# A change to a kernel

A Trainium2 kernel in raw Bass. Each change is traced through the code before it is run; then its result is given, and at the end why.

## The inputs

From the reference program:

~~~python
D_MODEL = 1024
BATCH = 1
SEQ = 512
DEPTH = 4
CHUNK = 64
N_META = 16
N_MIXERS = 3
N_POOL_LAYERS = (DEPTH + 2) // 3
N_DIFF_LAYERS = (DEPTH + 1) // 3
N_CONV_LAYERS = DEPTH // 3
POOL_WINDOWS = (2, 4, 8, 16)
POOL_GROUP = D_MODEL // len(POOL_WINDOWS)
DA_HEADS = 8
DA_HEAD_DIM = D_MODEL // (2 * DA_HEADS)
Q_BLOCK = 128
REL_BUCKETS = 32
REL_MAX_DIST = 128
CONV_WIDTH = 31
FFN_HIDDEN = ((8 * D_MODEL + 3 * 256 - 1) // (3 * 256)) * 256
RMS_EPS = 1e-6
LN_EPS = 1e-5
SUBLN_EPS = 1e-5
kernel_name = 'hybrid_pool_diffattn_conformer_trunk'
_drawn_inputs = setup_inputs
def setup_inputs(seed: int = 0) -> dict:
    key = jax.random.key(seed)
    ks = jax.random.split(key, 32)
    D, F = D_MODEL, FFN_HIDDEN
    return {
        'x': _normal(ks[0], (BATCH, SEQ, D), 1.0),
        'meta_tokens': _normal(ks[1], (N_META, D), 1.0),
        'norm_mix_g': 1.0 + _normal(ks[2], (DEPTH, D), 0.05),
        'norm_ffn_g': 1.0 + _normal(ks[3], (DEPTH, D), 0.05),
        'final_norm_g': 1.0 + _normal(ks[4], (D,), 0.05),
        'rel_bias_table': _normal(ks[5], (REL_BUCKETS, DA_HEADS), 0.5),
        'pool_w': _normal(ks[6], (N_POOL_LAYERS, len(POOL_WINDOWS), POOL_GROUP, POOL_GROUP), POOL_GROUP ** -0.5),
        'pool_b': _normal(ks[7], (N_POOL_LAYERS, D), 0.02),
        'pool_scale': 0.5 + _normal(ks[8], (N_POOL_LAYERS, D), 0.05),
        'attn_w_qkv': _normal(ks[9], (N_DIFF_LAYERS, D, 3 * D), D ** -0.5),
        'attn_w_o': _normal(ks[10], (N_DIFF_LAYERS, D, D), D ** -0.5),
        'attn_lambda_q1': _normal(ks[11], (N_DIFF_LAYERS, DA_HEAD_DIM), 0.1),
        'attn_lambda_k1': _normal(ks[12], (N_DIFF_LAYERS, DA_HEAD_DIM), 0.1),
        'attn_lambda_q2': _normal(ks[13], (N_DIFF_LAYERS, DA_HEAD_DIM), 0.1),
        'attn_lambda_k2': _normal(ks[14], (N_DIFF_LAYERS, DA_HEAD_DIM), 0.1),
        'attn_subln_g': 1.0 + _normal(ks[15], (N_DIFF_LAYERS, 2 * DA_HEAD_DIM), 0.05),
        'conv_w_in': _normal(ks[16], (N_CONV_LAYERS, D, 2 * D), D ** -0.5),
        'conv_b_in': _normal(ks[17], (N_CONV_LAYERS, 2 * D), 0.02),
        'conv_dw_w': _normal(ks[18], (N_CONV_LAYERS, CONV_WIDTH, D), CONV_WIDTH ** -0.5),
        'conv_dw_b': _normal(ks[19], (N_CONV_LAYERS, D), 0.02),
        'conv_ln_g': 1.0 + _normal(ks[20], (N_CONV_LAYERS, D), 0.05),
        'conv_ln_b': _normal(ks[21], (N_CONV_LAYERS, D), 0.02),
        'conv_w_out': _normal(ks[22], (N_CONV_LAYERS, D, D), D ** -0.5),
        'conv_b_out': _normal(ks[23], (N_CONV_LAYERS, D), 0.02),
        'ffn_w_gate': _normal(ks[24], (DEPTH, D, F), D ** -0.5),
        'ffn_w_up': _normal(ks[25], (DEPTH, D, F), D ** -0.5),
        'ffn_w_down': _normal(ks[26], (DEPTH, F, D), F ** -0.5),
    }
def setup_inputs(seed=0):
    import zlib
    import numpy as np
    out = dict(_drawn_inputs(seed))
    spreads = {}
    factors = {'conv_b_in': 6.062, 'conv_dw_b': 3.624, 'conv_ln_b': 6.416, 'conv_b_out': 4.35}
    for name, (base, spread) in spreads.items():
        noise = np.random.default_rng([zlib.crc32(name.encode()), seed]).standard_normal(out[name].shape)
        drawn = base * np.exp(spread * noise) if base else spread * noise
        out[name] = __import__('jax').numpy.asarray(drawn.astype(out[name].dtype))
    for name, factor in factors.items():
        out[name] = (out[name] * factor).astype(out[name].dtype)
    return out
~~~

## The kernel

This version passes the check below. Parts that the changes do not touch are left out, as marked.

~~~python
import itertools
import math
from contextlib import ExitStack
import numpy as np
import concourse.bass as bass
from concourse import mybir
F32 = mybir.dt.float32
F32R = mybir.dt.float32r
I32 = mybir.dt.int32
ALU = mybir.AluOpType
ACT = mybir.ActivationFunctionType
ds = bass.ds
P = 128
D = 1024
# ... lines 15 to 18 left out
NB = D // P
# ... lines 20 to 46 left out
QT = SEQ // P
RMS_EPS, LN_EPS, SUBLN_EPS = 1e-6, 1e-5, 1e-5
# ... lines 49 to 82 left out
ROWS = 50
# ... lines 84 to 138 left out
class Memory:
    def __init__(self, nc, ctx):
# ... lines 141 to 158 left out
        self.tok_x = new("tok_x", [P, 8])
        self.tok_r = new("tok_r", [P, 8])
        self.tok_t = new("tok_t", [P, 8])
        self.row_parts = new("row_parts", [P, 2 * QT])
# ... lines 163 to 168 left out
        self.z_hi = new("z_hi", [P, TILES, D], F32R)
        z_lo_at = new.offset
        self.z_lo = new("z_lo", [P, TILES, D], F32R)
# ... lines 172 to 177 left out
        self.vec_rows = new("vec_rows", [ROWS, D])
        self.x_rows = new("x_rows", [P, TILES, D])
        new = Placer(nc, z_lo_at, z_lo_at + 4 * TILES * D)
        self.bands_raw = new("bands_raw", [P, 4, LOW0])
        new = Placer(nc, keep, z_lo_at)
        self.row_squares = new("row_squares", [P, TILES, D])
# ... lines 184 to 205 left out
        self.bias = new("bias", [P, HEADS * TOK])
# ... lines 207 to 277 left out
        self.out_rows = new("out_rows", [P, QT, D])
        self.gain_rows = new("gain_rows", [P, D])
        self.out_squares = new("out_squares", [P, D])
class Semaphores:
    def __init__(self, sem):
# ... lines 283 to 298 left out
        self.hi_ready = sem("hi_ready")
        self.lo_ready = sem("lo_ready")
        self.negated = sem("negated")
        self.cv_added = sem("cv_added")
        self.lo_added = [sem(f"lo_added{n}") for n in range(2)]
        self.tile_used = sem("tile_used")
        self.h_ready = sem("h_ready")
        self.sumsq_ready = sem("sumsq_ready")
        self.token_sums = sem("token_sums")
        self.diag_ready = sem("diag_ready")
        self.rstd_sums = sem("rstd_sums")
        self.rstd_ready = sem("rstd_ready")
        self.y_hi_ready = sem("y_hi_ready")
        self.y_ready = sem("y_ready")
        self.gate_ready = sem("gate_ready")
        self.pairs_read = sem("pairs_read")
        self.silu_ready = sem("silu_ready")
        self.hid_ready = sem("hid_ready")
        self.hid_hi_ready = sem("hid_hi_ready")
        self.hidden_ready = sem("hidden_ready")
        self.tok_cleared = sem("tok_cleared")
        self.band_built = sem("band_built")
        self.band_hi_ready = sem("band_hi_ready")
        self.band_ready = sem("band_ready")
        self.bands_out = sem("bands_out")
        self.bands_in = sem("bands_in")
        self.tok_ready = sem("tok_ready")
        self.z_done = sem("z_done")
        self.z_hi_ready = sem("z_hi_ready")
        self.z_ready = sem("z_ready")
        self.h_biased = sem("h_biased")
        self.vec_bias_ready = sem("vec_bias_ready")
        self.pooled = sem("pooled")
        self.bias_cur_ready = sem("bias_cur_ready")
        self.qkv_read = sem("qkv_read")
        self.qk_hi_ready = sem("qk_hi_ready")
        self.qk_ready = sem("qk_ready")
        self.scores_done = sem("scores_done")
        self.scores_read = sem("scores_read")
        self.exps_ready = sem("exps_ready")
        self.weights_ready = sem("weights_ready")
        self.turned = sem("turned")
        self.turned_hi = sem("turned_hi")
        self.turned_lo = sem("turned_lo")
        self.pv_done = sem("pv_done")
        self.o_copied = sem("o_copied")
        self.o_squares = sem("o_squares")
        self.o_guessed = sem("o_guessed")
        self.o_diagonal = sem("o_diagonal")
        self.o_rooted = sem("o_rooted")
        self.om_diagonal = sem("om_diagonal")
        self.o_diag_rest = sem("o_diag_rest")
        self.o_r_split = sem("o_r_split")
        self.ones_rounded = sem("ones_rounded")
        self.o_normed = sem("o_normed")
        self.o_hi_ready = sem("o_hi_ready")
        self.o_lo_ready = sem("o_lo_ready")
        self.qk_meta_copied = sem("qk_meta_copied")
        self.v_meta_copied = sem("v_meta_copied")
        self.om_hi_ready = sem("om_hi_ready")
        self.om_ready = sem("om_ready")
        self.part_added = sem("part_added")
        self.late_done = sem("late_done")
        self.square_ready = sem("square_ready")
        self.square_pairs = sem("square_pairs")
        self.sig_ready = sem("sig_ready")
        self.vec_hi_ready = sem("vec_hi_ready")
        self.vec_lo_ready = sem("vec_lo_ready")
        self.u_ready = sem("u_ready")
        self.u_hi_ready = sem("u_hi_ready")
        self.u_lo_ready = sem("u_lo_ready")
        self.odd_swapped = sem("odd_swapped")
        self.taps_ready = sem("taps_ready")
        self.conv_done = sem("conv_done")
        self.cv_ready = sem("cv_ready")
        self.cv_sums = sem("cv_sums")
        self.cv_centred = sem("cv_centred")
        self.cv_scaled = sem("cv_scaled")
        self.cv_silu_ready = sem("cv_silu_ready")
        self.cv_hi_ready = sem("cv_hi_ready")
# ... lines 379 to 384 stand in the diff
        self.x_made = sem("x_made")
        self.t_hi_ready = sem("t_hi_ready")
        self.t_ready = sem("t_ready")
        self.part_read = sem("part_read")
        self.sums_ready = sem("sums_ready")
        self.op_hi = sem("op_hi")
        self.op_lo = sem("op_lo")
        self.products = sem("products")
        self.snaps = sem("snaps")
        self.c22_ready = sem("c22_ready")
        self.c11_ready = sem("c11_ready")
        self.c21_ready = sem("c21_ready")
        self.silu_parts = sem("silu_parts")
        self.hid_mixed = sem("hid_mixed")
        self.mixed_hi = sem("mixed_hi")
        self.mixed = sem("mixed")
def wait(eng, sem, value):
    if not (isinstance(value, int) and value <= 0):
        eng.wait_ge(sem, value)
def pool_sums(r):
    return sum(x not in SUMS_OF_PAIRS + SUMS_OF_ROWS for x in range(r))
def squares_before(r):
    return NB * sum(x in SUMS_OF_PAIRS + SUMS_OF_SQUARES for x in range(r))
def spreads(r):
    return sum(x < r for x in SPREADS)
def turn_number(h, what):
    if isinstance(h, int) and h == 1:
        return {"v": 0, "w01": 1, "w2": 2}[what]
    if isinstance(h, int) and h == HEADS + 1:
        return 6 * h - 9 + {"w3": 0, "sums": 1, "o": 2}[what]
    return h * 6 + ({"w3": 0, "v": 1, "sums": 2, "w01": 3, "o": 4, "w2": 5}[what] - 9)
def tile_number(h, j):
    if isinstance(h, int):
        order = (0, 1, QT, 2, 3) if h in GROUPS else (0, 1, 2, 3)
        return h * QT + sum(g < h for g in GROUPS) + order.index(j)
    return h * QT + j
def group_of(h):
    return GROUPS.get(h) if isinstance(h, int) else None
def group_cols(h):
    a, b = GROUPS[h]
    return slice(a * META, b * META)
def split_number(h, what):
    if isinstance(h, int) and h == 1:
        return {"v": 0, "w01": 1, "w2": 2}[what]
    return h * 4 + ({"w3": 0, "v": 1, "w01": 2, "w2": 3}[what] - 5)
def proj_banks(h_par, c):
    return 2 * ((h_par + c) % 2)
def tensor_taps(c):
    return LAST_TAPS if isinstance(c, int) and c == NB - 1 else TENSOR_TAPS
def score_parts(j):
    keys = META + (j + 1) * P if j < QT else META
    return [(0, 0, keys)] if keys <= 512 else [(0, 0, 512 - SPILL), (1, 512 - SPILL, keys)]
def trunk(nc, a, out):
    cols, first = plan()
    tiles = len(cols)
    ctx = ExitStack()
    with ctx:
        m = Memory(nc, ctx)
        s = Semaphores(lambda name: ctx.enter_context(nc.semaphore(name)))
        x_in = [ctx.enter_context(nc.semaphore(f"x_in{i}")) for i in range(TILES)]
        raw_in = [ctx.enter_context(nc.semaphore(f"raw_in{i}")) for i in range(SLOTS)]
        ps = ctx.enter_context(nc.psum_tensor("ps", [P, 8, 512], F32))
        rel_once = nc.dram_tensor("rel_once", [HEADS, REL_PITCH], F32, kind="Internal").ap()
        bands_dram = nc.dram_tensor("bands_scratch", [P, 4, BANDS], F32, kind="Internal").ap()
        rel_dram = nc.dram_tensor("rel_scratch", [HEADS, P, REL_PITCH], F32, kind="Internal").ap()
        def vec_col(row, block):
            return m.vec[:, ds(block * ROWS + row, 1)]
        def blk(t, d, t0=0, n=TOK):
            return t[:, ds(d * TOK + t0, n)]
        def halves(ap, half=HALF):
            return ap if half == SEQ else ap.rearrange("p (b n) -> p b n", b=2)
        def banks(b, half):
            return ps[:, b, 0:SEQ] if half == SEQ else ps[:, b:b + 2, 0:half]
        raw_flat = m.w_raw[:, :, :].rearrange("p s c -> p (s c)")
        ring = {"gate": (m.w_hi[:, :, :].rearrange("p s c -> p (s c)"), m.w_lo[:, :, :].rearrange("p s c -> p (s c)")),
                "up": (m.y_hi[:, :], m.y_lo[:, :])}
        def raw_of(kind, c0, c1):
            at = 2 * SLOT * (kind == "up")
            return raw_flat[:, at + c0 * SUB:at + c1 * SUB]
        def x_blocks(low, hw):
# ... lines 465 to 480 left out
        def _(sp):
# ... lines 482 to 510 left out
            def load_pairs(name, w0, w1, n):
                t0 = first[name]
                with sp.Fori(0, n // 2) as i:
                    for c in range(4):
                        free(t0 + c, i, 4)
                        load(t0 + c, i, 4, columns((w0, w1)[c % 2], 0, D, i * (2 * P) + (c // 2) * P), 0, SLOT)
# ... lines 517 to 525 left out
            def load_ffn(layer):
                wg, wu, wd = (a[name][layer] for name in ("ffn_w_gate", "ffn_w_up", "ffn_w_down"))
                part0, down0 = first[f"part{layer}"], first[f"down{layer}"]
                def load_product_pair(i, q):
                    f0 = HEAD_F + 2 * q
                    for slot, (w, f) in enumerate(((wg, f0 + 1), (wg, f0), (wu, f0 + 1), (wu, f0))):
# ... lines 532 to 535 left out
                        load(slot, 0, 4, columns(w, 0, D, i * (4 * P) + f * P), 0, SLOT)
# ... lines 537 to 570 left out
            with sp.Fori(0, HEADS) as i:
                for c, (k0, n, c0) in enumerate(((0, 8, 0), (0, 8, D), (0, 4, 2 * D), (4, 4, 2 * D))):
# ... lines 573 to 580 left out
            for c in range(LATE_TILES):
                free(t0 + NB + c, 0, 0)
                load(t0 + NB + c, 0, 0, w[EARLY * P:D, c * 2 * P:(c + 1) * 2 * P].rearrange("(k p) c -> p k c", p=P), 0, 512)
            load_ffn(1)
            w = a["conv_w_in"][0]
            load_pairs("conv_in", w[:, 0:D], w[:, D:2 * D], NB)
# ... lines 587 to 591 left out
            sp.dma_start(m.gain_rows[:, :], a["final_norm_g"].rearrange("(o n) -> o n", o=1).to_broadcast([P, D]))\
# ... lines 593 to 599 left out
        def _(pool):
            pool.memset(m.vec_rows[:, :], 0.0).then_inc(s.vec_zeroed, 1)
            pool.memset(m.tok_x[:, :], 1.0).then_inc(s.tok_cleared, 1)
# ... lines 603 to 662 left out
            pool.dma_start(m.bias[:, :].rearrange("p (h n) -> p h n", h=HEADS),
# ... lines 664 to 677 left out
            for hd in range(HEADS):
                pool.memset(m.bias[0:CHUNK, hd * TOK + BIAS0 + CHUNK:(hd + 1) * TOK], MASKED)
            pool.drain()
            pool.tensor_copy(m.bias_cur[:, :], m.bias[:, 0:TOK]).then_inc(s.bias_cur_ready, 1)
# ... lines 682 to 712 left out
            def next_head(hd):
                pool.wait_ge(s.scores_read, tile_number(hd - 1, QT - 1) + 1)
                pool.tensor_copy(m.bias_cur[:, :], m.bias[:, ds(hd * TOK, TOK)]).then_inc(s.bias_cur_ready, 1)
# ... lines 716 to 1451 left out
        def _(act):
# ... lines 1453 to 1460 left out
            def y_hi(d, hn, yn, row, t0, n):
                act.wait_ge(s.h_ready, d + (NB * hn + 1))
                act.activation(blk(m.y_hi, d, t0, n), blk(m.h, d, t0, n), ACT.Copy, scale=vec_col(row, d))\
# ... lines 1464 to 1468 left out
            def negative_hi(t):
                act.activation(m.w_lo[:, t % SLOTS, :], m.w_raw[:, t % SLOTS, :], ACT.Copy, scale=-1.0)\
# ... lines 1471 to 1488 left out
            def pool_layer(name, which, r, y_in, hn, yn, row):
# ... lines 1490 to 1501 left out
                def add_bias(d):
                    act.wait_ge(s.y_ready, NB * y_in + d + 1)
                    act.activation(blk(m.h, d), blk(m.h, d), ACT.Identity, bias=m.pool_bs[:, which, d:d + 1])\
# ... lines 1505 to 1509 left out
                for i in range(TILES):
# ... lines 1511 to 1515 left out
                    act.activation(m.z_hi[0:n, i, :].rearrange("p (b n) -> p b n", b=2), ps[0:n, base:base + 2, :],
                                   ACT.Copy, scale=m.tok_r[0:n, i:i + 1]).then_inc(s.z_hi_ready, 1)
# ... lines 1518 to 1641 left out
            def exponentials(h, j):
# ... lines 1643 to 1651 left out
                for c in range(2):
                    e = act.activation(scores[rows, c, 0:keys], scores[rows, c, 0:keys], ACT.Exp,
                                       bias=neg_max[rows, c:c + 1], accum_out=m.row_sum[rows, 5 * c + j:5 * c + j + 1])
# ... lines 1655 to 1692 left out
            def rest_of_diagonal():
                act.wait_ge(s.o_rooted, 1)
                act.activation(m.om_work[:, :], m.ident[:, :], ACT.Copy, scale=m.o_r[:, QT:QT + 1])
                for j in range(DVE_TILES, QT):
                    e = act.activation(m.o_diag[:, j * P:(j + 1) * P], m.ident[:, :], ACT.Copy, scale=m.o_r[:, j:j + 1])
                e.then_inc(s.o_diag_rest, 1)
            def o_diagonals(h):
                act.wait_ge(s.o_r_split, h + 1)
                for j in range(QT):
                    at = slice(j % 2 * P, (j % 2 + 1) * P)
                    act.activation(m.o_diag_hi[:, j // 2, at], m.ident[:, :], ACT.Copy, scale=m.o_r_hi[:, j:j + 1].bitcast(F32))
                    e = act.activation(m.o_diag_lo[:, j // 2, at], m.ident[:, :], ACT.Copy, scale=m.o_r_lo[:, j:j + 1])
# ... lines 1705 to 1787 left out
            for i, n in enumerate(TILE_ROWS):
                act.wait_ge(x_in[i], 32 if i == 0 else 16)
                e = act.activation(m.row_squares[0:n, i, :], m.x_rows[0:n, i, :], ACT.Square,
                                   accum_out=m.tok_x[0:n, i:i + 1])
# ... lines 1792 to 1796 left out
            act.activation(m.lam_s[:, 2:4], m.lam_s[:, 0:2], ACT.Exp).then_inc(s.lam_exps, 1)
# ... lines 1798 to 1801 left out
            ffn(0, H_FFN0, Y_ATTN, ROW_MIX + 1)
            act.wait_ge(s.tile_used, first["attn"])
            for t in (m.wtm[:, :, :], m.v_hi[0:STACK, 0:1, :], m.qkm_hi, m.qkm_lo, m.v_meta[:, 0:P].rearrange("p (o c) -> p o c", o=1)):
                n = t.shape[0]
                zero = m.ident[0:n, :].rearrange("p (o c) -> p o c", o=1).to_broadcast(list(t.shape))
                act.activation(t, zero, ACT.Copy, scale=0.0)
            act.activation(m.ones_r[:, :], m.ones[:, :], ACT.Copy).then_inc(s.ones_rounded, 1)
            act.drain()
            attention_step(0, True, False, False)
            attention_step(1, True, True, False)
            attention_step(2, True, True, True)
            with act.Fori(3, HEADS - 2) as h:
                attention_step(h, True, True, True)
            for h in (HEADS - 2, HEADS - 1):
                attention_step(h, True, True, True)
            attention_step(HEADS, False, True, True)
            attention_step(HEADS + 1, False, False, True)
            for d in range(NB):
                y_hi(d, H_ATTN, Y_FFN1, ROW_FFN + 1, 0, TOK)
                act.activation(blk(m.o_square, d), blk(m.h, d), ACT.Square).then_inc(s.square_ready, 1)
                if d in (1, 3):
                    split_hi(first["up1"] + d // 2, 0, 0, SLOT)
            ffn(1, H_FFN1, Y_CONV, ROW_MIX + 2)
            def clear_edges():
                for t in (m.tap_hi, m.tap_lo):
                    for at in (LAST_TAPS + 1, LAST_TAPS - TENSOR_TAPS, 0):
                        act.activation(t[:, :, at, :], m.ident[:, :].rearrange("p (b c) -> p b c", b=2), ACT.Copy, scale=0.0)
                for t in (m.u_hi, m.u_lo):
                    act.activation(t[:, :, :, 0], m.ident[:, 0:4].rearrange("p (a b) -> p a b", a=2), ACT.Copy, scale=0.0)
                act.wait_ge(s.vec_lo_ready, 1)
            def conv_gate(c):
                if isinstance(c, int) and c == 0:
                    clear_edges()
                par = conv_parity[0] % 2
                conv_parity[0] += 1
                wait(act, s.conv_done, c - 1)
                if not (isinstance(c, int) and c < 2):
                    swap_odd(c - 2, par)
                for tap in range(tensor_taps(c)):
                    for dst, w in ((m.tap_hi, m.vec_hi), (m.tap_lo, m.vec_lo)):
                        e = act.activation(dst[:, par, LAST_TAPS - tap, :], m.diag[:, :], ACT.Copy,
                                           scale=w[:, ds(c * ROWS + (ROW_DW + tap), 1)].bitcast(F32))
                e.then_inc(s.taps_ready, 1)
                act.wait_ge(s.pairs_read, c + (2 * HEAD_F + 1))
                act.activation(m.cv_sig[:, :], m.cv_gate[:, :], ACT.Sigmoid, bias=vec_col(ROW_CONV_IN + 1, c))\
                   .then_inc(s.sig_ready, 1)
                act.wait_ge(s.u_ready, c + 1)
                act.activation(m.u_hi[:, par, :, 1:PLANE], m.cv_u[:, :].rearrange("p (i b) -> p b i", b=2), ACT.Copy)\
                   .then_inc(s.u_hi_ready, 1)
            def swap_odd(c, par):
                wait(act, s.cv_ready, c)
                act.activation(m.cv_swap[0:GROUP, :], ps[GROUP:P, 4 * par + 2, 0:HALF], ACT.Copy)
                act.activation(m.cv_swap[GROUP:P, :], ps[0:GROUP, 4 * par + 3, 1:HALF + 1], ACT.Copy)\
                   .then_inc(s.odd_swapped, 1)
            conv_parity = [0]
            act.wait_ge(s.tile_used, first["conv_in"])
            act.activation(m.vec_hi[:, :], m.vec[:, :], ACT.Copy).then_inc(s.vec_hi_ready, 1)
            rounds("conv_in", NB, 2, NB // 2, conv_gate, True, negate=True)
            act.wait_ge(s.conv_done, NB - 1)
            swap_odd(NB - 2, 0)
            for g in (2, 3):
                split_hi(first["conv_out"] + g, 0, 0, SLOT)
            act.wait_ge(s.conv_done, NB)
            swap_odd(NB - 1, 1)
            squares(s.cv_centred, 0, m.cv, m.cv_square)
            for c in range(NB):
                act.wait_ge(s.cv_scaled, c + 1)
                act.activation(blk(m.cv, c), blk(m.cv, c), ACT.Silu, scale=vec_col(ROW_LNG, c),
                               bias=vec_col(ROW_LNB, c)).then_inc(s.cv_silu_ready, 1)
                act.wait_ge(s.cv_silu_ready, c + 1)
                act.activation(blk(m.cv_hi, c), blk(m.cv, c), ACT.Copy).then_inc(s.cv_hi_ready, 1)
            def conv_out(d):
                y_hi(d, H_CONV, Y_FFN2, ROW_FFN + 2, 0, TOK)
                act.activation(blk(m.cv_square, d), blk(m.h, d), ACT.Square).then_inc(s.square_ready, 1)
            rounds("conv_out", NB, 1, 2, conv_out, True, 2, {2: [(first["up2"] - 4 + c, SLOT) for c in range(2)], 3: []})
            ffn(2, H_FFN2, Y_POOL3, ROW_MIX + 3)
            pool_layer("pool3", 1, R_POOL3, Y_POOL3, H_POOL3, Y_FFN3, ROW_FFN + 3)
            ffn(3, None, None, None, META, SEQ)
            for i in range(QT):
                for b in range(2):
# ... lines 1882 to 1887 stand in the diff
                    .then_inc(s.first_ready, 1)
        @block.vector
        def _(dve):
            def split_lo(t, i, per, n):
                if n == 0:
                    return
                slot = t % SLOTS
                dve.wait_ge(s.hi_ready, i * per + (t + 1))
                dve.tensor_tensor(m.w_lo[:, slot, 0:n], m.w_raw[:, slot, 0:n],
                                  m.w_hi[:, slot, 0:n].bitcast(F32), ALU.subtract).then_inc(s.lo_ready, 1)
            def y_lo(d, yn, row, t0, n):
                dve.wait_ge(s.y_hi_ready, d + (NB * yn + 1))
                dve.scalar_tensor_tensor(out=blk(m.y_lo, d, t0, n), in0=blk(m.h, d, t0, n), scalar=vec_col(row, d),
                                         in1=blk(m.y_hi, d, t0, n).bitcast(F32), op0=ALU.mult, op1=ALU.subtract)\
                   .then_inc(s.y_ready, 1)
            def rsqrt_seed(x, r):
                dve.drain()
                return dve.tensor_scalar(r.bitcast(I32), x.bitcast(I32), -0.5, RSQRT_SEED, ALU.mult, ALU.add)
            def rsqrt_steps(x, r, t):
                for c0, c1, c2 in ((CUBIC, -1.25 / CUBIC, 1.875), (-0.5, None, 1.5)):
                    dve.drain()
                    dve.scalar_tensor_tensor(out=t, in0=r, scalar=c0, in1=r, op0=ALU.mult, op1=ALU.mult)
                    dve.drain()
                    dve.tensor_tensor(t, t, x, ALU.mult)
                    dve.drain()
                    if c1 is not None:
                        dve.scalar_tensor_tensor(out=t, in0=t, scalar=c1, in1=t, op0=ALU.add, op1=ALU.mult)
                        dve.drain()
                    dve.scalar_tensor_tensor(out=r, in0=t, scalar=c2, in1=r, op0=ALU.add, op1=ALU.mult)
                dve.drain()
            def rsqrt(x, r, n):
                rsqrt_seed(x, r)
                rsqrt_steps(x, r, m.tok_t[:, 0:n])
            def add_squares(r, j, square):
                dve.wait_ge(s.square_ready, squares_before(r) + 2 * j + 2)
                a, b = blk(square, 2 * j), blk(square, 2 * j + 1)
                dve.tensor_tensor(a, a, b, ALU.add).then_inc(s.square_pairs, 1)
            def rstd_of(r, eps, n=5, spread=True, before_copy=None):
                dve.wait_ge(s.token_sums, r + 1)
                sums = m.tok_x[:, 0:n] if r in SUMS_OF_ROWS else ps[:, 7, 0:n]
                if r in SUMS_OF_PAIRS:
                    sums = m.tok_x[:, 0:n]
                    dve.tensor_reduce(out=sums, in_=ps[:, 7, 0:n * len(LN_SUMS)].rearrange("p (j n) -> p n j", n=n),
                                      axis=mybir.AxisListType.X, op=ALU.add)
                    dve.drain()
                e = dve.tensor_scalar(m.tok_x[:, 0:n], sums, 1.0 / D, eps, ALU.mult, ALU.add)
                if not spread:
                    e.then_inc(s.rstd_ready, 1)
                rsqrt(m.tok_x[:, 0:n], m.tok_r[:, 0:n], n)
                if not spread:
                    dve.engine_nop().then_inc(s.tok_ready, 1)
                    return
                for i in range(QT):
                    dve.tensor_scalar(m.square[:, i * P:(i + 1) * P], m.ident[:, :], m.tok_r[:, i:i + 1], None,
                                      ALU.mult)
                dve.tensor_scalar(m.square[:, QT * P:TOK], m.ident[:, P - META:P], m.tok_r[:, QT:QT + 1], None,
                                  ALU.mult).then_inc(s.diag_ready, 1)
                if before_copy:
                    before_copy()
                dve.wait_ge(s.rstd_sums, spreads(r) + 1)
                dve.tensor_copy(halves(m.rstd[:, :]), banks(6, HALF)).then_inc(s.rstd_ready, 1)
                dve.drain()
            def rounds(name, groups, per_group, n_rounds, epilogue, before=None, early=0, first_part=None, given=None,
                       split=True):
                tiles_of = ahead(name, groups, per_group, n_rounds)
                per_round = groups // n_rounds
                def one(i, last, head=False):
                    for g in range(per_round):
                        if first_part and early:
                            first_part(i * per_round + g)
                        for t, n in given[g] if last and given and g in given else tiles_of(last, g):
                            if split and not (last and g < early):
                                split_lo(t + (early if head else 0), i, per_round * per_group, n)
                        if first_part and not early:
                            first_part(i * per_round + g)
                        if head and g == 0 and before:
                            before()
                        epilogue(i * per_round + g)
                begin = 0
                if before or early:
# ... lines 1968 to 1973 left out
            def pool_layer(name, which, r, yn, hn, row):
# ... lines 1975 to 1993 left out
                rstd_of(r, RMS_EPS, TILES, False)
                if name == "pool0":
                    dve.wait_ge(s.lam_in, 16 * 4)
                    for n in range(2):
                        dve.drain()
                        e = dve.tensor_tensor_reduce(out=m.lam_prod[:, :], in0=m.lam_rows[:, 2 * n, :],
                                                     in1=m.lam_rows[:, 2 * n + 1, :], scale=1.0, scalar=0.0, op0=ALU.mult,
# ... lines 2001 to 2003 left out
                for i in range(TILES):
# ... lines 2005 to 2007 left out
                    dve.scalar_tensor_tensor(out=two[0], in0=ps[0:n, base:base + 2, :], scalar=m.tok_r[0:n, i:i + 1],
# ... lines 2009 to 2040 left out
            def ffn(layer, r, yn, row, t0=0, half=HALF):
# ... lines 2042 to 2190 left out
                rounds(f"up{layer}", HEAD_F, 2, HEAD_F // 2, pair, lambda: rstd_of(r, RMS_EPS))
# ... lines 2192 to 2222 left out
            def row_maxima(h, par, j):
# ... lines 2224 to 2229 left out
                dve.memset(m.tok_t[:, 7:8], 0.0)
                neg_max = m.neg_max1 if j == 1 else m.neg_max
                for part, k0, k1 in score_parts(j):
                    top = (m.row_max, m.row_max1)[part]
                    at = PAIR_AT[j] if j < 2 else 0
                    for c in range(2):
                        bank = (4, proj_banks(par, 1))[part] + c
                        dve.tensor_tensor_reduce(out=m.scores[rows, c, at + k0:at + k1],
                                                 in0=ps[rows, bank, at + part * HALF:at + part * HALF + k1 - k0],
                                                 in1=m.bias_cur[rows, col + k0:col + k1], scale=1.0,
# ... lines 2240 to 2244 left out
            def meta_maxima(h):
                rows = group_cols(h)
                n = rows.stop - rows.start
                for c in range(2):
                    dve.tensor_tensor_reduce(out=m.meta_scores[rows, c, 0:n], in0=ps[rows, 4 + c, META_AT:META_AT + n],
                                             in1=m.bias_meta[rows, rows], scale=1.0, scalar=LOWEST, op0=ALU.add, op1=ALU.max,
# ... lines 2251 to 2339 left out
            def read_projection(h, par, c, x, scale):
                dve.wait_ge(s.tile_used, h * 4 + (first["attn"] + (1, 2, 4)[c]))
                dve.scalar_tensor_tensor(out=halves(x[:, :]), in0=banks(proj_banks(par, c), HALF), scalar=scale,
# ... lines 2343 to 2352 left out
            def attention_step(h, par, mid, old):
# ... lines 2354 to 2371 left out
                if isinstance(h, int) and h == 0:
                    rstd_of(R_ATTN, RMS_EPS)
# ... lines 2374 to 2494 left out
            dve.tensor_tensor(m.diag[:, :], m.ident[:, 0:GROUP], m.ident[:, GROUP:P], ALU.add)
            dve.tensor_tensor(m.vec_lo[:, :], m.vec[:, :], m.vec_hi[:, :].bitcast(F32), ALU.subtract)\
               .then_inc(s.vec_lo_ready, 1)
            def add_products(c, par):
                dve.wait_ge(s.conv_done, c + 1)
                for r in range(2):
                    rows = slice(r * GROUP, (r + 1) * GROUP)
                    even = m.cv[rows, ds(c * TOK, TOK)].rearrange("p (n b) -> p b n", b=2)[:, 0, :]
                    dve.tensor_tensor(even, ps[rows, 4 * par + 2 + r, 0:HALF], even, ALU.add)
                dve.wait_ge(s.odd_swapped, c + 1)
                odd = blk(m.cv, c).rearrange("p (n b) -> p b n", b=2)[:, 1, :]
                dve.tensor_tensor(odd, odd, m.cv_swap[:, :], ALU.add).then_inc(s.cv_ready, 1)
            def conv_block(c):
                par = conv_parity[0] % 2
                base = 4 * par
                conv_parity[0] += 1
                r2 = halves(m.rstd[:, :])
                dve.wait_ge(s.tile_used, c * 2 + (first["conv_in"] + 2))
                dve.tensor_tensor(halves(m.cv_gate[:, :]), banks(base + 2, HALF), r2, ALU.mult)\
                   .then_inc(s.pairs_read, 1)
                dve.tensor_tensor(halves(m.cv_a[:, :]), banks(base, HALF), r2, ALU.mult)
                dve.drain()
                dve.wait_ge(s.sig_ready, c + 1)
                dve.scalar_tensor_tensor(out=m.cv_u[:, UPAD:], in0=m.cv_a[:, :], scalar=vec_col(ROW_CONV_IN, c),
                                         in1=m.cv_sig[:, :], op0=ALU.add, op1=ALU.mult).then_inc(s.u_ready, 1)
                dve.drain()
                sums = (blk(m.cv, c), m.cv_odd[:, :])
                for n, tap in enumerate(range(tensor_taps(c), TAPS)):
                    u = m.cv_u[:, tap:tap + TOK]
                    if n == 0:
                        dve.tensor_scalar(sums[0], u, vec_col(ROW_DW + tap, c), vec_col(ROW_DWB, c), ALU.mult, ALU.add)
                    elif n == 1:
                        dve.tensor_scalar(sums[1], u, vec_col(ROW_DW + tap, c), None, ALU.mult)
                    else:
                        if n % 2 == 0:
                            dve.drain()
                        dve.scalar_tensor_tensor(out=sums[n % 2], in0=u, scalar=vec_col(ROW_DW + tap, c),
                                                 in1=sums[n % 2], op0=ALU.mult, op1=ALU.add)
                    if n == 3:
                        dve.wait_ge(s.u_hi_ready, c + 1)
                        dve.tensor_tensor(m.u_lo[:, par, :, 1:PLANE], m.cv_u[:, :].rearrange("p (i b) -> p b i", b=2),
                                          m.u_hi[:, par, :, 1:PLANE].bitcast(F32),
                                          ALU.subtract).then_inc(s.u_lo_ready, 1)
                    if n == 5 and not (isinstance(c, int) and c == 0):
                        add_products(c - 1, 1 - par)
                dve.drain()
                dve.tensor_tensor(sums[0], sums[0], sums[1], ALU.add)
            def conv_start():
                dve.memset(m.cv_u[:, 0:UPAD], 0.0)
                for c in (2, 3):
                    split_lo(first["conv_in"] + c, 0, 0, SLOT)
                rstd_of(R_CONV, RMS_EPS)
            rounds("conv_in", NB, 2, NB // 2, conv_block, conv_start, split=False)
            dve.drain()
            add_products(NB - 1, 1)
            dve.wait_ge(s.lo_ready, first["conv_out"] + 2)
            split_lo(first["conv_out"] + 2, 0, 0, SLOT)
            dve.wait_ge(s.cv_sums, 1)
            dve.tensor_scalar(halves(m.cv_mean[:, :]), banks(4, HALF), 1.0 / D, None, ALU.mult)
            dve.drain()
            for c in range(NB):
                dve.tensor_tensor(blk(m.cv, c), blk(m.cv, c), m.cv_mean[:, :], ALU.subtract)\
                   .then_inc(s.cv_centred, 1)
            for d in range(LN_SINGLE, NB, 2):
                add_squares(R_LN, d // 2, m.cv_square)
            rstd_of(R_LN, LN_EPS, before_copy=lambda: split_lo(first["conv_out"] + 3, 0, 0, SLOT))
            def cv_lo(c):
                dve.wait_ge(s.cv_hi_ready, c + 1)
                dve.tensor_tensor(blk(m.cv_lo, c), blk(m.cv, c), blk(m.cv_hi, c).bitcast(F32), ALU.subtract)\
                   .then_inc(s.cv_lo_ready, 1)
            for c in range(NB):
                dve.tensor_tensor(blk(m.cv, c), blk(m.cv, c), m.rstd[:, :], ALU.mult).then_inc(s.cv_scaled, 1)
                if c >= 2:
                    cv_lo(c - 2)
            for c in (NB - 2, NB - 1):
                cv_lo(c)
            out_rounds("conv_out", 1, 2, HALF, 0, ROW_CONV_OUT, Y_FFN2, ROW_FFN + 2, (0, 2, 4, 6), 2,
                       {2: [(first["up2"] - 4 + c, SLOT) for c in range(2)], 3: []})
            ffn(2, R_FFN2, Y_POOL3, ROW_MIX + 3)
            pool_layer("pool3", 1, R_POOL3, Y_FFN3, H_POOL3, ROW_FFN + 3)
# ... lines 2575 to 2590 stand in the diff
INPUTS = """x meta_tokens norm_mix_g norm_ffn_g final_norm_g rel_bias_table pool_w pool_b pool_scale
    attn_w_qkv attn_w_o attn_lambda_q1 attn_lambda_k1 attn_lambda_q2 attn_lambda_k2 attn_subln_g
    conv_w_in conv_b_in conv_dw_w conv_dw_b conv_ln_g conv_ln_b conv_w_out conv_b_out
    ffn_w_gate ffn_w_up ffn_w_down""".split()
def kernel(**inputs):
    import concourse.bacc as bacc
    from concourse.bass_utils import run_bass_kernel_spmd
    nc = bacc.Bacc("TRN2", target_bir_lowering=False, num_devices=1)
    arrays, a = {}, {}
    for name in INPUTS:
        arrays[f"in_{name}"] = np.ascontiguousarray(inputs[name])
        a[name] = nc.dram_tensor(f"in_{name}", arrays[f"in_{name}"].shape, F32, kind="ExternalInput").ap()
    out = nc.dram_tensor("out_rows_dram", (1, SEQ, D), F32, kind="ExternalOutput").ap()
    trunk(nc, a, out)
    r = run_bass_kernel_spmd(nc, [arrays], core_ids=[0])
    return r.results[0]["out_rows_dram"]
~~~

## The check

Each version is built for the chip and then run in the instruction-level simulator with its race detector on. The run must end, and the outputs must be finite and agree with the reference within bounds. A version can fail by a data race, a semaphore race, a deadlock, NaN or inf, wrong values, a read of memory that it has not written, or a refusal by the build. The simulator fills memory that was never written with NaN and refuses most reads of bytes that still belong to an earlier tile.

## Change 1, to the kernel above

~~~diff
--- before.py
+++ after.py
@@ -379,6 +379,8 @@
         self.cv_lo_ready = sem("cv_lo_ready")
         self.rows_done = sem("rows_done")
         self.row_summed = sem("row_summed")
+        self.first_mean = sem("first_mean")
+        self.row_guessed = sem("row_guessed")
         self.first_gained = sem("first_gained")
         self.first_ready = sem("first_ready")
         self.second_ready = sem("second_ready")
@@ -1882,6 +1884,11 @@
                     act.wait_ge(s.rows_done, 2 * i + b + 1)
                     act.activation(m.out_squares[:, b * SEQ:(b + 1) * SEQ], ps[:, 2 * i + b, :], ACT.Square,
                                    accum_out=m.row_parts[:, 2 * i + b:2 * i + b + 1]).then_inc(s.row_summed, 1)
+                act.wait_ge(s.first_mean, i + 1)
+                act.activation(m.tok_t[:, i:i + 1], m.row_parts[:, 2 * i + 1:2 * i + 2], ACT.Ln, scale=1.0 / D,
+                               bias=m.tok_x[:, i:i + 1])
+                act.drain()
+                act.activation(m.tok_r[:, i:i + 1], m.tok_t[:, i:i + 1], ACT.Exp, scale=-0.5).then_inc(s.row_guessed, 1)
                 act.wait_ge(s.first_gained, i + 1)
                 act.wait_ge(s.tok_ready, 2 + i + 1)
                 act.activation(m.out_rows[:, i, 0:SEQ], m.out_rows[:, i, 0:SEQ], ACT.Copy, scale=m.tok_r[:, i:i + 1])\
@@ -2575,16 +2582,24 @@
             ffn(3, R_FFN3, None, None, META, SEQ)
             dve.wait_ge(s.gain_in, 16)
             for i in range(QT):
-                x, r = m.tok_x[:, i:i + 1], m.tok_r[:, i:i + 1]
+                x, r, mean = m.tok_x[:, i:i + 1], m.tok_r[:, i:i + 1], m.tok_x[:, QT + i:QT + i + 1]
                 dve.wait_ge(s.row_summed, 2 * i + 1)
                 dve.tensor_tensor(m.out_rows[:, i, 0:SEQ], ps[:, 2 * i, :], m.gain_rows[:, 0:SEQ], ALU.mult)\
                    .then_inc(s.first_gained, 1)
-                dve.tensor_scalar(x, m.row_parts[:, 2 * i:2 * i + 1], 1.0 / D, RMS_EPS, ALU.mult, ALU.add)
+                dve.tensor_scalar(x, m.row_parts[:, 2 * i:2 * i + 1], 1.0 / D, RMS_EPS, ALU.mult, ALU.add)\
+                   .then_inc(s.first_mean, 1)
                 dve.drain()
                 dve.wait_ge(s.row_summed, 2 * i + 2)
-                dve.scalar_tensor_tensor(out=x, in0=m.row_parts[:, 2 * i + 1:2 * i + 2], scalar=1.0 / D, in1=x,
+                dve.scalar_tensor_tensor(out=mean, in0=m.row_parts[:, 2 * i + 1:2 * i + 2], scalar=1.0 / D, in1=x,
                                          op0=ALU.mult, op1=ALU.add)
-                rsqrt(x, r, 1)
+                dve.drain()
+                dve.wait_ge(s.row_guessed, i + 1)
+                dve.scalar_tensor_tensor(out=mean, in0=mean, scalar=-0.5, in1=r, op0=ALU.mult, op1=ALU.mult)
+                dve.drain()
+                dve.tensor_tensor(mean, mean, r, ALU.mult)
+                dve.drain()
+                dve.scalar_tensor_tensor(out=r, in0=mean, scalar=1.5, in1=r, op0=ALU.add, op1=ALU.mult)
+                dve.drain()
                 dve.engine_nop().then_inc(s.tok_ready, 1)
                 dve.scalar_tensor_tensor(out=m.out_rows[:, i, SEQ:], in0=ps[:, 2 * i + 1, :], scalar=r,
                                          in1=m.gain_rows[:, SEQ:], op0=ALU.mult, op1=ALU.mult).then_inc(s.second_ready, 1)
~~~

### Trace

1. The diff, in order.
   - Semaphores: `first_mean` and `row_guessed` are added.
   - ScalarE tail, per `i` in 0..3: after the two Square activations, a wait on `first_mean` at i+1. Then Ln from `row_parts[:, 2i+1]` with bias `tok_x[:, i]` into `tok_t[:, i]`, a drain, and Exp into `tok_r[:, i]`, which increments `row_guessed`.
   - VectorE tail: `mean = tok_x[:, QT+i]` is introduced, and the first `tensor_scalar` increments `first_mean`.
   - VectorE tail: the sum goes to `mean` instead of `x`. `rsqrt(x, r, 1)` becomes a drain, a wait on `row_guessed`, and one Newton step in three instructions with drains.

2. Bounds. `row_parts` is `[P, 2 * QT]`, 8 columns with QT = 512/128 = 4. Column 2i+1 reaches 7. `tok_x`, `tok_r` and `tok_t` are `[P, 8]`. `mean` uses columns 4..7 and `r` uses 0..3. All are in range, and no SBUF space is added.

3. Semaphore number. Two names are added. The Trainium skill (Architecture, "The Big Picture") gives 256 hardware semaphores per NeuronCore, of which some are reserved. The printed list holds roughly a hundred, plus `x_in` and `raw_in`. The omitted lines 283 to 298 can hold few more, so the limit does not bind.

4. Is the arithmetic right? `x` = S0/D + eps. Ln computes ln(S1/D + x), and Exp with scale -0.5 gives the reciprocal root of the full mean. `mean` on VectorE is S1/D + x. The step is mean·(-0.5)·r, then ·r, then (that + 1.5)·r, which is the Newton formula r(1.5 - 0.5·m·r²). The Ln argument is at least 1e-6 and positive, so no NaN arises. A table error of a few hundred ulp squares away. Values agree when the operands are fresh.

5. Can the waits form a cycle?
   - i = 0: ScalarE does Square b=0 (`row_summed` 1) and b=1 (`row_summed` 2), then waits for `first_mean` 1. VectorE waits for `row_summed` 1, multiplies, increments `first_gained` and then `first_mean` to 1, waits for `row_summed` 2, writes `mean`, and waits for `row_guessed` 1. ScalarE passes and raises it.
   - i = 2: the values are 5, 6, 3, 3 in the same shape.
   - i = 3: 7, 8, 4, 4. `tok_ready` is still awaited at 2+i+1, and `engine_nop` raises it once per trip.
   
   Nothing awaited lies behind its own waiter. No deadlock appears.

6. Cross-engine use of `x`. VectorE writes `tok_x[:, i]`, and the increment is on that instruction. ScalarE reads it as bias after `first_mean` i+1. VectorE then writes column 4+i, not column i, so the bias read has no later writer. The VectorE read of `x` follows its `dve.drain()`. This is closed by the separate `mean` column.

7. Cross-engine use of `r` and `tok_t`. ScalarE writes `tok_r[:, i]` after `first_mean`. Earlier VectorE reads of `tok_r` and `tok_t` in `rstd_of` precede that increment, with drains between. VectorE reads `r` after `row_guessed` i+1, carried by the Exp. VectorE then overwrites `r`, drains and raises `tok_ready`, and the ScalarE Copy with scale `tok_r[:, i:i+1]` waits for it. The final loop no longer uses `tok_t` on VectorE. Closed both ways.

8. PSUM banks. The new instructions touch no PSUM. VectorE reads bank 2i after `row_summed` 2i+1 and bank 2i+1 after 2i+2, so both Squares have let go of their banks. No collision is added.

9. Same-engine order on ScalarE. Tok_t is written by Ln and read by Exp. `act.drain()` stands between them, so that pair closes.

10. What orders the other new ScalarE read? The writer is the Square for b=1: `accum_out=m.row_parts[:, 2 * i + b:2 * i + b + 1]).then_inc(s.row_summed, 1)`. The reader is the next ScalarE activation, `act.activation(m.tok_t[:, i:i + 1], m.row_parts[:, 2 * i + 1:2 * i + 2], ACT.Ln, ...)`. Between them stands only `act.wait_ge(s.first_mean, i + 1)`.

11. Does `first_mean` imply that the second Square has finished? Its increment sits on the `tensor_scalar` reading `row_parts[:, 2 * i:2 * i + 1]`, and VectorE had only waited for `row_summed` at 2i+1. For i = 0 that is 1, the b=0 Square. The wait for 2 comes after that instruction. For i = 2, `first_mean` 3 rests on `row_summed` 5, while the column read, 5, is published at 6. For i = 3, 4 rests on 7 and the data on 8. Every trip lacks the edge.

12. Could queue order supply it? The Trainium skill (VectorE page, on the DRAIN) says that a ScalarE accumulator output used as the next op's `scale` operand is read stale without a semaphore, and that the compiler treats a same-engine read after write as needing one. Here it is the stream input rather than scale, but it is the same kind of dependence. The kernel respects this elsewhere on ScalarE: Silu into `m.cv` increments `cv_silu_ready`, and ScalarE itself waits for it before copying `m.cv`. In the old tail only VectorE read `row_parts`, after 2i+2. The new Ln has neither a wait on `row_summed` 2i+2 nor a drain, so the read stays unordered.

13. Weighing. Legality, bounds, arithmetic, deadlock and the VectorE side all close. The remaining fault is the read of `row_parts[:, 2i+1]` by Ln behind the accumulator write of the preceding Square, present on all four trips and independent of schedule. The forecast is that the race detector reports an unordered write and read in SBUF at i = 0, before output values are compared.

Verdict before the run: it fails with a data race (chance of passing: 7 in 100).

### Result

The version failed with a data race.

~~~text
RaceCondition: Single-core race (core 0)
READ(row_parts_65) without proper synchronization with prior op WRITE(row_parts_65) which is Activation instruction #1376, but this READ is only synchronized with Activation instructions through #1375.
Prior Instruction I-16065 : ACT Activation wait:S[rows_done]>=2 out=[dt.float32@out_squares_150_set+512:[[1024, 128], [1, 512]], dt.float32@row_parts_65_set+1:[[8, 128], [1, 1]]] in=[dt.float32@ps_set+512:[[4096, 128], [1, 512]], 0, 1, 0] func=ActivationFunctionType.Square  update:S[row_summed]++1
Current Instruction I-16067 : ACT Activation wait:S[first_mean]>=1 out=[dt.float32@tok_t_64_set:[[8, 128], [1, 1]]] in=[dt.float32@row_parts_65_set+1:[[8, 128], [1, 1]], dt.float32@tok_x_62_set:[[8, 128], [1, 1]], 0.0009765625, 0] func=ActivationFunctionType.Ln 
~~~

## Trying a fix

Steps 10 and 11 found this fault. Activation #1376, I-16065, is the b=1 Square writing `row_parts` column 1. I-16067 is the Ln reading it, synchronized only through #1375, the b=0 Square. ScalarE must itself wait for `row_summed` 2i+2 before Ln.

~~~diff
--- before.py
+++ after.py
@@ -1886,4 +1886,5 @@
                                    accum_out=m.row_parts[:, 2 * i + b:2 * i + b + 1]).then_inc(s.row_summed, 1)
                 act.wait_ge(s.first_mean, i + 1)
+                act.wait_ge(s.row_summed, 2 * i + 2)
                 act.activation(m.tok_t[:, i:i + 1], m.row_parts[:, 2 * i + 1:2 * i + 2], ACT.Ln, scale=1.0 / D,
                                bias=m.tok_x[:, i:i + 1])
~~~

The second Square carries the increment to 2i+2, so its accumulator write is complete before Ln on all four trips. Both Squares precede the wait, so it cannot deadlock, and the next increment lies behind it. The drain already orders Ln before Exp, and the VectorE exchanges have their own waits. No space or semaphore is added. What remains is a hidden race on `tok_r` or `tok_t`, or a Ln and Exp guess too coarse for one Newton step; both look unlikely. Chance of passing: 90 in 100.

The patched version passed the check.

The pass confirms that the edge ends the race and that the counts, build and values hold in the simulator; the patched version was not run on a chip. It cures the fault and gives up no part of the change, since Ln needs the second sum anyway. "ScalarE must itself wait" is too strong: an `act.drain()` before Ln, like the one that orders Ln before Exp, is another way to supply the order.

## Why change 1 failed

On ScalarE and VectorE, a same-engine read after write needs an edge from which the writer's completion follows. The race detector enforces this, and the Trainium skill's VectorE page says that queue order does not supply it. Before the change the printed tail had no ScalarE read of `row_parts`; VectorE read each column after its own count.

A chip is exposed too: a stale sum would give a bad guess that one Newton step need not mend, though the `first_mean` round trip may sometimes hide it.

The trace in hindsight. The forecast before the run was right, and steps 10 and 11 decided it.

Step 12 has one false clause: "In the old tail only VectorE read `row_parts`, after 2i+2". VectorE was the only reader, but it read column 2i after 2i+1 and only column 2i+1 after 2i+2. The finding does not depend on it.

The message settles the doubt whether a ScalarE accumulator output read as a stream input needs the edge in the checker. The failing run left steps 4 and 5 open; the patched version's pass bears them out in the simulator: it ended, and its values agreed with the reference. Step 3 rested partly on left-out declarations and a rough count, but the patched version, which adds no semaphore, builds.

To carry over. When an added ScalarE or VectorE instruction reads what an earlier instruction on the same engine wrote, an accumulator output included, check that a wait covers that write or that a drain stands between them. A semaphore returned by another engine proves nothing about the waiting engine's own write if no wait of that other engine covered the write before raising it.
